# A change to a kernel

A Trainium2 kernel in raw Bass. Each change is traced through the code before it is run; then its result is given, and at the end why.

## The inputs

From the reference program:

~~~python
D_MODEL = 1024
BATCH = 1
SEQ = 512
DEPTH = 1
DEC_BATCH = 1
DEC_SEQ = 64
PAST_LEN = 512
CHUNK = 64
SSM_WIDTH = D_MODEL
SSM_GROUP = 16
SSM_GROUPS = SSM_WIDTH // SSM_GROUP
SSM_STATE = 64
N_HEADS = 16
HEAD_DIM = 64
N_KV_HEADS = 4
Q_PER_KV = N_HEADS // N_KV_HEADS
ATT_WIDTH = N_HEADS * HEAD_DIM
KV_WIDTH = N_KV_HEADS * HEAD_DIM
WINDOW = 128
WIN_CHUNKS = WINDOW // CHUNK
N_MEM = 256
X_HEADS = 4
X_HEAD_DIM = D_MODEL // X_HEADS
X_WIDTH = X_HEADS * X_HEAD_DIM
D_FF = 4 * D_MODEL
EPS = 1e-6
NEG_INF = -1e30
OFF_Q = SSM_WIDTH
OFF_K = OFF_Q + ATT_WIDTH
OFF_V = OFF_K + KV_WIDTH
OFF_GS = OFF_V + KV_WIDTH
OFF_GA = OFF_GS + D_MODEL
IN_WIDTH = OFF_GA + D_MODEL
kernel_name = "hybrid_s5_swa_streaming_step"
~~~

The reference program's inputs, by name, type and shape:

~~~text
x_prompt: float32 [1, 512, 1024]
x_sample: float32 [1, 64, 1024]
mem_prompt: float32 [1, 256, 1024]
cache_win_k: float32 [1, 1, 128, 4, 64]
cache_win_v: float32 [1, 1, 128, 4, 64]
state_ssm_re: float32 [1, 1, 64, 64]
state_ssm_im: float32 [1, 1, 64, 64]
cache_mem_k: float32 [1, 1, 256, 4, 256]
cache_mem_v: float32 [1, 1, 256, 4, 256]
norm_mix_pre: float32 [1, 1024]
norm_mix_post: float32 [1, 1024]
w_in: float32 [1, 1024, 4608]
ssm_a_re: float32 [1, 64, 64]
ssm_a_im: float32 [1, 64, 64]
ssm_log_dt: float32 [1, 64]
ssm_b_re: float32 [1, 64, 64, 16]
ssm_b_im: float32 [1, 64, 64, 16]
ssm_c_re: float32 [1, 64, 16, 64]
ssm_c_im: float32 [1, 64, 16, 64]
ssm_d: float32 [1, 1024]
w_glu: float32 [1, 1024, 1024]
attn_sinks: float32 [1, 16]
p_ssm: float32 [1, 1024, 1024]
p_att: float32 [1, 1024, 1024]
w_out: float32 [1, 1024, 1024]
norm_x_pre: float32 [1, 1024]
norm_x_post: float32 [1, 1024]
norm_mem: float32 [1, 1024]
w_xq: float32 [1, 1024, 1024]
w_xk: float32 [1, 1024, 1024]
w_xv: float32 [1, 1024, 1024]
w_xo: float32 [1, 1024, 1024]
norm_ff_pre: float32 [1, 1024]
norm_ff_post: float32 [1, 1024]
w_ff1: float32 [1, 1024, 4096]
w_ff2: float32 [1, 4096, 1024]
~~~

## The kernel

This version passes the check below. Parts that the changes do not touch are left out, as marked.

~~~python
import math
from contextlib import ExitStack
import concourse.bass as bass
from concourse import mybir
F32 = mybir.dt.float32
F32R = mybir.dt.float32r
I32 = mybir.dt.int32
ACT = mybir.ActivationFunctionType
ALU = mybir.AluOpType
AX = mybir.AxisListType
P = 128
D = 1024
KT = D // P
TP, TS = 512, 64
TT = TP + TS
HT = TT // 2
EPS = 1e-6
NMEM = 256
CH = 64
NKV, HD = 4, 64
KV = NKV * HD
PAIRS = 32
SB = 4
NB = TT // SB
NBP = TP // SB
PB = 4
MAGIC = 1.5 * 2.0 ** 23
TWO_PI = 2 * math.pi
# ... lines 29 to 31 left out
T_Z, T_PATT, T_GLU, T_PSSM, T_WOUT = 0, 36, 44, 52, 60
T_XK, T_XV, T_XQ, T_XO, T_FF = 68, 76, 84, 92, 100
QUARTERS = 4
T_END = T_FF + 16 * QUARTERS
AHEAD = 3
SSM_SLABS = {m: list(range(12 + 3 * m, 15 + 3 * m)) for m in range(8)}
G_MIX_PRE, G_MIX_POST, G_X_PRE, G_X_POST, G_MEM, G_FF_PRE, G_FF_POST, G_D = range(8)
VEC_ROWS = ("norm_mix_pre", "norm_mix_post", "norm_x_pre", "norm_x_post", "norm_mem", "norm_ff_pre", "norm_ff_post",
            "ssm_d")
class Chain:
    def __init__(self, eng, sem):
        self.eng, self.sem, self.base, self.k, self.i, self.per = eng, sem, 0, 0, None, 0
    def __call__(self, ins):
        self.k += 1
        ins.then_inc(self.sem, 1)
        self.eng.wait_ge(self.sem, self.base + self.k + (0 if self.i is None else self.i * self.per))
    def enter(self, i, first, per):
        self.base += self.k - first * per
        self.k, self.i, self.per, self.first = 0, i, per, first
    def leave(self, end):
        assert self.k == self.per, (self.k, self.per)
        self.base += end * self.per
        self.k, self.i = 0, None
def build(nc, a):
    ds = bass.ds
    ctx = ExitStack()
    with ctx:
        def at(off, name, shape, dt=F32):
            with ExitStack() as s:
                if off:
                    s.enter_context(nc.sbuf_tensor(f"below_{name}", [P, off // 4], F32))
                return s.enter_context(nc.sbuf_tensor(name, shape, dt))
# ... lines 64 to 112 left out
        def nxt(name, shape, dt=F32):
            n = 4
            for s in shape[1:]:
                n *= s
            r = at(off[0], name, shape, dt)
            off[0] += (n + 31) // 32 * 32
            return r
# ... lines 120 to 196 left out
        gp = ctx.enter_context(nc.psum_tensor("gp", [P, 4, 512], F32))
        sp_ = ctx.enter_context(nc.psum_tensor("sp", [P, 4, 512], F32))
        x_copy = nc.dram_tensor("x_scratch", (P, KT * TT), F32).ap()
        gates = nc.dram_tensor("gates_scratch", (16, P, TT), F32).ap()
        def att_slab(k):
            return q4[:, k // 2, :, (k % 2) * CH:(k % 2 + 1) * CH]
# ... lines 203 to 205 left out
        def by_time(ap):
            return ap.rearrange("p (s c) -> p c s", s=SB)
        def sem(name):
            return ctx.enter_context(nc.semaphore(name))
# ... lines 210 to 340 left out
        UNITS = ("h", 0, 1, 2, 3)
# ... lines 342 to 344 left out
        PAIR = {"g0": gp[:, 0:2], "g1": gp[:, 2:4], "s": sp_[:, 2:4]}
        X_TILES = {(0, 4): 0, (1, 2): 1, (1, 5): 2, (2, 2): 3, (2, 5): "h"}
        def o_tile(u, c):
            return oh[:, c, :] if u == "h" else oT[:, u, 512 * c:512 * c + 512]
        def s_tile(u):
            return s1h[:] if u == "h" else s1[:, u, :]
        row_ps = [sp_[:, 0:2], sp_[:, 2:4], gp[:, 2:4], sp_[:, 0:2], sp_[:, 2:4]]
        IN_X0, IN_ATT, IN_Y, IN_Y2, IN_MIX, IN_X1, IN_X2, IN_FF = (8 * n for n in range(8))
        N_RAW = 16
        ACT_BEFORE = {T_Z: 0, T_PATT: 36, T_GLU: 36, T_PSSM: 44, T_WOUT: 44, T_XK: 52, T_XQ: 68}
        DVE_BEFORE = {T_Z: 0, T_PATT: 0, T_GLU: 8, T_PSSM: 8, T_WOUT: 16, T_XK: 16, T_XQ: 16, T_XO: 24, T_FF: 32}
        TG = 96
        NTG = TT // TG
        ADDS = {1: 0, 2: 7, 3: 14, 5: 21}
        XD = {1: 0, 3: 8, 5: 16}
        SUM_BANK = {1: 0, 2: 0, 3: 2, 4: 2, 5: 2}
        SQUARES = {1: 0, 2: 8, 3: 16, 4: 24, 5: 32}
        block = ctx.enter_context(nc.Block())
        @block.sync
        def _(sp):
            def load_w(t, s, src):
                if not isinstance(t, int) or t >= 2:
                    sp.wait_ge(wl_done, t - 1)
                sp.dma_start(wraw[s][:], src).then_inc(w_loaded[s], 16)
# ... lines 369 to 396 left out
            for t0, name in ((T_PATT, "p_att"), (T_GLU, "w_glu"), (T_PSSM, "p_ssm"), (T_WOUT, "w_out"), (T_XK, "w_xk"),
                             (T_XV, "w_xv"), (T_XQ, "w_xq"), (T_XO, "w_xo")):
                for j in range(8):
                    load_w(t0 + j, j % 2, w_of[name][:, :, j * P:(j + 1) * P])
                    if t0 == T_PATT and j >= 3:
                        load_gate = j - 3
                        if load_gate == 0:
# ... lines 404 to 410 left out
                        sp.dma_start(gate[:, load_gate % 2], gates[8 + load_gate]).then_inc(gate_loaded[load_gate % 2], 16)
                    if t0 == T_GLU and j < 7:
                        n = 5 + j
                        sp.wait_ge(gsig_ready, n - 1)
                        sp.dma_start(gate[:, n % 2], gates[8 + n if n < 8 else n - 8]).then_inc(gate_loaded[n % 2], 16)
                    if (t0 == T_PSSM and j >= 6) or (t0 == T_WOUT and j < 2):
                        n = (6 + j if t0 == T_PSSM else 14 + j)
                        sp.wait_ge(gsig_ready, n - 1)
                        sp.dma_start(gate[:, n % 2], gates[n - 8]).then_inc(gate_loaded[n % 2], 16)
                    if t0 == T_WOUT and j in (0, 3):
                        i = j // 3
                        if i == 1:
                            sp.wait_ge(memr_used, 1)
                        sp.dma_start(memr[:], a["mem_prompt"][0, i * P:(i + 1) * P, :]).then_inc(mem_loaded[i], 16)
                    if t0 == T_XO and j == 5:
                        sp.wait_ge(gemm_done, T_XO + 1)
                        sp.dma_start(gff[:], a["norm_ff_post"][0].partition_broadcast(P)).then_inc(gff_loaded, 16)
                    if t0 == T_XK and j == 4:
                        sp.wait_ge(gemm_done, T_XK)
                        sp.dma_start(smk[:], a["cache_mem_k"][0, 0].rearrange("(m p) h d -> p m (h d)", p=P)).then_inc(smk_loaded, 16)
# ... lines 431 to 450 left out
        def _(pool):
# ... lines 452 to 463 left out
            def bk(ap, shape):
                return ap.unsqueeze(len(ap.shape)).broadcast_to(shape)
            def phase_args(m):
                sh = [P, PB, NB]
                th = bk(thl[:, 0, ds(PB * m, PB)], sh)
                tl = bk(thl[:, 1, ds(PB * m, PB)], sh)
                ci = cidx[:].unsqueeze(1).broadcast_to(sh)
                e0 = earg[:, 0].rearrange("p (j c) -> p j c", j=PB)
                e1 = earg[:, 1].rearrange("p (j c) -> p j c", j=PB)
                g.tensor_tensor(e1, ci, tl, ALU.mult)
                seq(g.tensor_tensor(e0, ci, th, ALU.mult))
                pool.wait_ge(turns_ready, m + 1)
                seq(g.tensor_tensor(e0, e0, turns[:], ALU.subtract))
                g.tensor_tensor(e0, e0, e1, ALU.add).then_inc(earg_ready, 1)
# ... lines 478 to 509 left out
            def e_table(m):
                if m >= 2:
                    pool.wait_ge(h_ready, m - 1)
                pool.wait_ge(trig_ready, m + 1)
                e0 = earg[:, 0].rearrange("p (j c) -> p j c", j=PB)
                e1 = earg[:, 1].rearrange("p (j c) -> p j c", j=PB)
                g.tensor_tensor(ei[m % 2][:], e0, e1, ALU.mult).then_inc(e_ready, 1)
                pool.wait_ge(e_ready, m + 1)
# ... lines 518 to 547 left out
            def add_square(n, k):
                pool.wait_ge(sq_ready, SQUARES[n] + k + 1)
                g.tensor_tensor(acc[:], acc[:], sq[:, k % 2], ALU.add).then_inc(sq_used, 1)
                pool.wait_ge(sq_used, ADDS[n] + k)
            def add_x(first, k):
                pool.wait_ge(x_part, first + k + 1)
                g.tensor_tensor(x[:, k, :], x[:, k, :], raw[:, k % 2, :], ALU.add).then_inc(x_done, 1)
# ... lines 555 to 566 left out
            def gain(u, c):
                if c == 0:
                    pool.wait_ge(ssq_ready, u + 1)
                else:
                    pool.wait_ge(ff2_evac, 37 + u)
                g.tensor_tensor(o_tile(u, c), o_tile(u, 0) if c == 0 else s_tile(u), gff[:, 512 * c:512 * c + 512], ALU.mult) \
                 .then_inc(gained, 1)
            pool.wait_ge(gff_loaded, 16)
            for c in range(2):
                for u in range(4):
                    gain(u, c)
                    if c and u == 2:
                        pool.wait_ge(th_ready, 1)
                        y = oh[0:TS].rearrange("p c x -> p (c x)")
                        g.tensor_tensor(y, y, xT[0:TS, 4, :], ALU.add).then_inc(yh_ready, 1)
        @block.scalar
        def _(act):
            seq = Chain(act, act_seq)
            s_ = nc.scalar
            def split_h(t, j):
                w, s = j % 2, j % 4
                act.wait_ge(w_loaded[w], 8 * (t - w) + 16)
                if not isinstance(t, int) or t >= 4:
                    act.wait_ge(gemm_done, t - 3)
                s_.activation(wH[s][:], wraw[w][:], ACT.Copy).then_inc(wh_done, 1)
            def result(j):
                return gp[:, 2 * (j % 2):2 * (j % 2) + 2, 0:HT]
            def halves(ap):
                return ap.rearrange("p (h c) -> p h c", h=2)
# ... lines 596 to 600 left out
            def row_root(i):
                n = tok[i][1]
                act.wait_ge(x_loaded[i], 16)
                seq(s_.activation(xsq[i][0:n, :], xin[0:n, i, :], ACT.Square, accum_out=xss[0:n, 0, i:i + 1]))
                s_.activation(xss[0:n, 1, i:i + 1], xss[0:n, 0, i:i + 1], ACT.Sqrt, bias=eps[0:n, 0:1], scale=1.0 / D) \
                  .then_inc(xr_ready, 1)
            def row_h(i):
                t0, n = tok[i]
                act.wait_ge(xnt_ps, i + 1)
                last = s_.activation(aH[:, :, t0:t0 + n].rearrange("p (b k) q -> p b k q", b=2),
                                     row_ps[i].rearrange("p b (k q) -> p b k q", k=4)[:, :, :, 0:n], ACT.Copy)
                last.then_inc(xh_done, 1) if i < 4 else last.then_inc(in_h, KT)
# ... lines 613 to 624 left out
            def square(n, src, k):
                if k == 0:
                    if n > 1:
                        act.wait_ge(sum_ps, n - 1)
                    s_.activation(acc[:], src, ACT.Square).then_inc(sq_ready, 1)
                else:
                    if k > 2:
                        act.wait_ge(sq_used, ADDS[n] + k - 2)
                    s_.activation(sq[:, k % 2], src, ACT.Square).then_inc(sq_ready, 1)
            def square_for_pe(src, k):
                if k >= 2:
                    act.wait_ge(x4_used, k - 1)
                s_.activation(sq[:, k % 2], src, ACT.Square).then_inc(sq_ready, 1)
            def root(n):
                act.wait_ge(sum_ps, n)
                s_.activation(rms[0:TG, 0, 0:NTG], sp_[0:TG, SUM_BANK[n], HT:HT + NTG], ACT.Sqrt, bias=eps[0:TG, 0:1], scale=1.0 / D) \
                  .then_inc(root_ready, 1)
            def keep_rstd(n, i):
                act.wait_ge(rstd_ps, n)
                s_.activation(halves(rs[:]), sp_[:, 0:2, 0:HT], ACT.Copy).then_inc(rs_ready, 1)
            def cut_x(gain, k):
                s_.activation(aH[:, k, :], x[:, k, :], ACT.Copy, scale=gains[:, 8 * gain + k:8 * gain + k + 1]).then_inc(in_h, 1)
            n_raw = [0]
            def cut_h(dst, src):
                n_raw[0] += 1
                act.wait_ge(raw_ready, n_raw[0])
                s_.activation(dst, src, ACT.Copy).then_inc(in_h, 1)
# ... lines 652 to 668 left out
            def whole_turns(m):
                act.wait_ge(earg_ready, m) if m else act.wait_ge(thl_ready, 1)
                for j in range(PB):
                    last = s_.activation(turns[:, j, :], cidx[:], ACT.Identity, bias=magic[:, 0:1],
                                         scale=thl[:, 0, PB * m + j:PB * m + j + 1])
                seq(last)
                s_.activation(turns[:], turns[:], ACT.Identity, bias=magic[:, 1:2]).then_inc(turns_ready, 1)
            def trig(m):
                act.wait_ge(earg_ready, m + 1)
                if m >= 2:
                    act.wait_ge(h_ready, m - 1)
                for j in range(PB):
                    s_.activation(rho[m % 2][:, j, :], cmask[:], ACT.Copy, scale=thl[:, 2, PB * m + j:PB * m + j + 1])
                seq(s_.activation(earg[:, 1], earg[:, 0], ACT.Abs))
                s_.activation(er[m % 2][:].rearrange("p j c -> p (j c)"), earg[:, 1], ACT.Sin, scale=-TWO_PI, bias=halfpi[:, 0:1])
                s_.activation(earg[:, 1], earg[:, 1], ACT.Sin, scale=-math.pi, bias=halfpi[:, 0:1])
                s_.activation(earg[:, 0], earg[:, 0], ACT.Sin, scale=math.pi).then_inc(trig_ready, 1)
# ... lines 686 to 722 left out
            def xt_copy(m):
                act.wait_ge(tab_ps, m + 1)
                s_.activation(xt[:].rearrange("p c (a s) q -> p (c a) (s q)", a=2), sp_[:, :, 0:2 * P], ACT.Copy).then_inc(xtab_cp, 1)
                if m >= 2:
                    act.wait_ge(y_ps, m - 1)
                s_.activation(toep[m % 2][:].rearrange("p (b c) -> p b c", b=2), sp_[:, 0:2, T0:T0 + 64], ACT.Copy).then_inc(toep_cp, 1)
            def evac_gate(t, j, n):
                act.wait_ge(gemm_done, t + 1)
                if not isinstance(n, int) or n >= 2:
                    act.wait_ge(gate_stored[j % 2], 8 * (n - j % 2))
                s_.activation(halves(sq[:, j % 2]), result(j), ACT.Copy).then_inc(evac_act, 1)
                act.wait_ge(evac_act, t + 1)
                act.dma_start(gates[ds(n, 1)].rearrange("o p c -> p (o c)"), sq[:, j % 2]).then_inc(gate_stored[j % 2], 16)
            def z_out(t):
                if t < 20:
                    evac_z(t, t)
                else:
                    evac_gate(t, t, t - 20)
            def ssm_step(m):
                for i, t in enumerate(SSM_SLABS[m]):
                    split_h(t + AHEAD, t + AHEAD)
                    z_out(t)
                    if i == 0 and m < 6:
                        whole_turns(m + 2)
                    if i == 1 and m < 7:
                        xt_copy(m + 1)
                if m < 6:
                    trig(m + 2)
# ... lines 751 to 777 left out
            def soften(n, b, c0, half):
                if half == 0:
                    act.wait_ge(m_ready, n + 1)
                for i in range(4 * half, 4 * half + 4):
                    last = s_.activation(sc[b][:, i, c0:192], sc[b][:, i, c0:192], ACT.Exp, bias=negm[:, b, i:i + 1],
                                         accum_out=den[:, b, i:i + 1])
                if half:
                    last.then_inc(p_ready, 1)
                    s_.activation(esink[:, b, :], esink[:, b, :], ACT.Exp).then_inc(es_ready, 1)
            def band_step(n, b, wide=True, c0=0):
                for h in range(2):
                    if wide:
                        act.wait_ge(pt_ps, 2 * n + h + 1)
                        s_.activation(pta[b][:, 4 * h:4 * h + 4, :],
                                      sp_[:, 0, :].rearrange("p (i c) -> p i c", i=4), ACT.Copy).then_inc(pta_cp, 1)
                    if c0 is not None:
                        soften(n + 1, 1 - b, c0, h)
                act.wait_ge(inv_ps, n + 1)
                if not isinstance(n, int) or n:
                    act.wait_ge(att_done, n)
                s_.activation(inv[:].rearrange("p r c -> p (r c)"), sp_[:, 3, :], ACT.Copy).then_inc(inv_cp, 1)
# ... lines 799 to 822 left out
            def gate_sig(n):
                act.wait_ge(gate_loaded[n % 2], 16 * (n // 2 + 1))
                if n >= 2:
                    act.wait_ge(evac_dve, n - 1)
                s_.activation(gsig[:, n % 2], gate[:, n % 2], ACT.Sigmoid).then_inc(gsig_ready, 1)
# ... lines 828 to 850 left out
            def mem_norm(i):
                act.wait_ge(mem_loaded[i], 16)
                if i == 1:
                    act.wait_ge(mm_ps, 1)
                seq(s_.activation(memn[:], memr[:], ACT.Square, accum_out=memss[:, i:i + 1]))
                s_.activation(memss[:, 2 + i:3 + i], memss[:, i:i + 1], ACT.Sqrt, bias=eps[:, 0:1], scale=1.0 / D) \
                  .then_inc(mn_ready, 1)
            def mem_cut(i):
                act.wait_ge(mm_ps, i + 1)
                for k in range(KT):
                    last = s_.activation(mmH[:, k, i * P:(i + 1) * P], sp_[:, 2 + k // 4, (k % 4) * P:(k % 4 + 1) * P],
                                         ACT.Copy, scale=gains[:, 8 * G_MEM + k:8 * G_MEM + k + 1])
                last.then_inc(mmh_done, 1)
# ... lines 864 to 875 left out
            def evac_mem(t, j):
                act.wait_ge(gemm_done, t + 1)
                if t >= T_XV + 2:
                    act.wait_ge(kvt_ps, t - T_XK - 1)
                dst = mkT[:, j, :] if t < T_XV else mvT[:, j % 2, :]
                s_.activation(dst, gp[:, 2 * (j % 2), 0:NMEM], ACT.Copy).then_inc(evac_act, 1)
# ... lines 882 to 902 left out
            def cross_soft(i):
                n = tok[i][1]
                act.wait_ge(xm_ready, i + 1)
                if i >= 2:
                    act.wait_ge(xpt_ps, 2 * i - 2)
                for h in range(4):
                    last = s_.activation(pc[i % 2][0:n, h, :], gp[0:n, 2 * (i % 2) + h // 2, (h % 2) * NMEM:(h % 2 + 1) * NMEM],
                                         ACT.Exp, bias=negm[0:n, i % 2, h:h + 1], scale=1.0 / 16,
                                         accum_out=den[0:n, i % 2, h:h + 1])
                last.then_inc(xp_ready, 1)
# ... lines 913 to 942 left out
            def square_unit(u, c):
                if u == "h":
                    act.wait_ge(fold_ps, c + 1)
                    return s_.activation(dump[0:TS, 5 * c + 4, :], sp_[0:TS, 2 + c, :], ACT.Square, accum_out=tst[0:TS, c, 4:5])
                act.wait_ge(ff2_evac, 32 + 5 * c + u)
                return s_.activation(dump[:, 5 * c + u, :], o_tile(u, 0) if c == 0 else s_tile(u), ACT.Square,
                                     accum_out=tst[:, c, u:u + 1])
            def root_unit(i, n):
                s_.activation(tst[0:n, 3, i:i + 1], tst[0:n, 1, i:i + 1], ACT.Sqrt, bias=tst[0:n, 2, i:i + 1], scale=1.0 / D) \
                  .then_inc(root5_ready, 1)
            def x_copy_tok(u, n):
                act.wait_ge(xtok_ps, n + 1)
                if u == "h":
                    s_.activation(xT[0:TS, 4, :].rearrange("p (b c) -> p b c", b=2), sp_[0:TS, 0:2, :], ACT.Copy).then_inc(xtok_cp, 1)
                else:
                    s_.activation(xT[:, u, :].rearrange("p (b c) -> p b c", b=2), sp_[:, 0:2, :], ACT.Copy).then_inc(xtok_cp, 1)
# ... lines 959 to 987 left out
        def _(dve):
            seq = Chain(dve, dve_seq)
            v = nc.vector
            def split_l(t, j):
                w, s = j % 2, j % 4
                dve.wait_ge(wh_done, t + 1)
                v.tensor_tensor(wL[s][:], wraw[w][:], wH[s][:], ALU.subtract).then_inc(wl_done, 1)
            def result(j):
                return gp[:, 2 * (j % 2):2 * (j % 2) + 2, 0:HT]
            def halves(ap):
                return ap.rearrange("p (h c) -> p h c", h=2)
            n_in = [0]
            def cut_l(dst, src, h):
                n_in[0] += 1
                dve.wait_ge(in_h, n_in[0])
                v.tensor_tensor(dst, src, h, ALU.subtract).then_inc(in_l, 1)
# ... lines 1004 to 1008 left out
            def row_scale(i):
                n = tok[i][1]
                dve.wait_ge(xr_ready, i + 1)
                seq(v.reciprocal(xss[0:n, 2, i:i + 1], xss[0:n, 1, i:i + 1]))
                if i >= 2:
                    dve.wait_ge(xnt_ps, i - 1)
                if i == 0:
                    dve.wait_ge(gmix_loaded, 16)
                v.scalar_tensor_tensor(xn[0:n, i % 2], xin[0:n, i], xss[0:n, 2, i:i + 1], gmix[0:n], ALU.mult, ALU.mult) \
                 .then_inc(xnt_ready, 1)
            def row_l(i):
                t0, n = tok[i]
                dve.wait_ge(xh_done, i + 1) if i < 4 else dve.wait_ge(in_h, KT)
                c = slice(t0, t0 + n)
                last = v.tensor_tensor(aL[:, :, c].rearrange("p (b k) q -> p b k q", b=2),
                                       row_ps[i].rearrange("p b (k q) -> p b k q", k=4)[:, :, :, 0:n],
                                       aH[:, :, c].rearrange("p (b k) q -> p b k q", b=2), ALU.subtract)
                last.then_inc(xl_done, 1) if i < 4 else last.then_inc(in_l, KT)
# ... lines 1027 to 1042 left out
            def inverse(n):
                dve.wait_ge(root_ready, n)
                v.reciprocal(rms[0:TG, 1, 0:NTG], rms[0:TG, 0, 0:NTG]).then_inc(rinv_ready, 1)
            def scaled(n, gain, k):
                return v.scalar_tensor_tensor(halves(raw[:, k % 2, :]), halves(o[:, k, :]),
                                              gains[:, 8 * gain + k:8 * gain + k + 1], sp_[:, 0:2, 0:HT], ALU.mult, ALU.mult)
            def cut_x(gain, k):
                n_in[0] += 1
                dve.wait_ge(in_h, n_in[0])
                v.scalar_tensor_tensor(aL[:, k, :], x[:, k, :], gains[:, 8 * gain + k:8 * gain + k + 1], aH[:, k, :],
                                       ALU.mult, ALU.subtract).then_inc(in_l, 1)
            def post_norm(n, gain):
                inverse(n)
                dve.wait_ge(rstd_ps, n)
                for k in range(KT):
                    seq(scaled(n, gain, k))
                    v.tensor_tensor(x[:, k, :], x[:, k, :], raw[:, k % 2, :], ALU.add).then_inc(x_done, 1)
            def post_norm_with_pool(n, gain, pre, between=None):
                inverse(n)
                dve.wait_ge(rstd_ps, n)
                for k in range(KT):
                    if k >= 2:
                        dve.wait_ge(x_done, XD[n] + k - 1)
                    scaled(n, gain, k).then_inc(x_part, 1)
                    if between:
                        between(k)
                    if k:
                        cut_x(pre, k - 1)
                cut_x(pre, KT - 1)
            def d(i):
                return dz[:, i]
            def tt(out, x0, x1, op):
                seq(v.tensor_tensor(out, x0, x1, op))
# ... lines 1076 to 1145 left out
            def b4(ap, m):
                return ap[:, ds(PB * m, PB)].unsqueeze(2)
# ... lines 1148 to 1182 left out
            def y_out(m):
                dve.wait_ge(y_ps, m + 1)
                u = z[:, m, :].rearrange("p (s c) -> p s c", s=SB)
                v.scalar_tensor_tensor(u, u, gains[:, 8 * G_D + m:8 * G_D + m + 1], y_slot, ALU.mult, ALU.add).then_inc(y_evac, 1)
            def ssm_step(m):
                t0 = SSM_SLABS[m][0] + AHEAD
                turn_in(m)
                split_l(t0, t0)
                scan_and_turn(m)
                split_l(t0 + 1, t0 + 1)
                split_l(t0 + 2, t0 + 2)
# ... lines 1194 to 1275 left out
            def mem_scale(i):
                dve.wait_ge(mn_ready, i + 1)
                seq(v.reciprocal(memss[:, 4 + i:5 + i], memss[:, 2 + i:3 + i]))
                v.tensor_scalar(memn[:], memr[:], memss[:, 4 + i:5 + i], None, ALU.mult).then_inc(memr_used, 1)
            def mem_cut(i):
                dve.wait_ge(mmh_done, i + 1)
                for k in range(KT):
                    c = slice(i * P, (i + 1) * P)
                    last = v.scalar_tensor_tensor(mmL[:, k, c], sp_[:, 2 + k // 4, (k % 4) * P:(k % 4 + 1) * P],
                                                  gains[:, 8 * G_MEM + k:8 * G_MEM + k + 1], mmH[:, k, c],
                                                  ALU.mult, ALU.subtract)
                last.then_inc(mml_done, 1)
# ... lines 1288 to 1293 left out
            def kv_out(i):
                dve.wait_ge(kvt_ps, i + 1)
                dst = mk if i < 8 else mv
                v.tensor_copy(dst[:, :, (i % 8) * P:(i % 8 + 1) * P],
                              sp_[:, 2 + i % 2, 0:2 * P].rearrange("p (m c) -> p m c", m=2)).then_inc(kvt_cp, 1)
            split_l(T_XK + 3, 3)
            def beside_post(k):
                split_l(T_XK + k + 1 + AHEAD, k + 1 + AHEAD)
                if k:
                    kv_out(k - 1)
# ... lines 1304 to 1317 left out
            def cross_max(i):
                n = tok[i][1]
                dve.wait_ge(xs_ps, i + 1)
                if i:
                    dve.wait_ge(xm_ready, i)
                if i >= 2:
                    dve.wait_ge(xp_ready, i - 1)
                ps = gp[0:n, 2 * (i % 2):2 * (i % 2) + 2, :].rearrange("p b (h c) -> p b h c", h=2)
                seq(v.reduce_max(mxw[0:n, 0:4].rearrange("p (b h) -> p b h", b=2), ps, axis=AX.X))
                v.tensor_scalar(negm[0:n, i % 2, 0:4], mxw[0:n, 0:4], -1.0 / 16, None, ALU.mult).then_inc(xm_ready, 1)
            def cross_norm(i):
                n = tok[i][1]
                dve.wait_ge(xp_ready, i + 1)
                seq(v.reciprocal(rden[0:n, i % 2, 0:4], den[0:n, i % 2, 0:4]))
                p = pc[i % 2][0:n]
                v.tensor_tensor(p, p, rden[0:n, i % 2, 0:4].unsqueeze(2).broadcast_to([n, 4, NMEM]), ALU.mult) \
                 .then_inc(xn_ready, 1)
# ... lines 1335 to 1356 left out
            def pair(q, j):
                return PAIR[FF1_PAIR[q][j]][:, :, 0:HT]
            def evac_unit(q, c, n):
                u = UNITS[n]
                if n < 4:
                    dve.wait_ge(unit_ps, 8 * q + 4 * c + n + 1)
                else:
                    dve.wait_ge(gemm_done, T_FF + 16 * q + 8 + 4 * c + 4)
                dst = s_tile(u) if q == 3 and c == 1 else o_tile(u, c)
                if q == 0:
                    v.tensor_copy(dst, FF2_BANK[c][u]).then_inc(ff2_evac, 1)
                else:
                    v.tensor_tensor(dst, o_tile(u, c), FF2_BANK[c][u], ALU.add).then_inc(ff2_evac, 1)
            def finish_unit(u, roots):
                dve.wait_ge(root5_ready, roots)
                if u == "h":
                    seq(v.reciprocal(tst[0:TS, 4, 4:5], tst[0:TS, 3, 4:5]))
                    v.scalar_tensor_tensor(oh[0:TS], sp_[0:TS, 2:4, :], tst[0:TS, 4, 4:5],
                                           gff[0:TS].rearrange("p (c x) -> p c x", c=2), ALU.mult, ALU.mult).then_inc(th_ready, 1)
                else:
                    seq(v.reciprocal(tst[:, 4, u:u + 1], tst[:, 3, u:u + 1]))
                    dve.wait_ge(gained, 5 + u)
                    v.scalar_tensor_tensor(oT[:, u, :], oT[:, u, :], tst[:, 4, u:u + 1], xT[:, u, :], ALU.mult, ALU.add) \
                     .then_inc(y_ready, 1)
# ... lines 1381 to 1383 left out
            for q in range(QUARTERS):
# ... lines 1385 to 1395 left out
                for j in range(8):
                    t = T_FF + 8 + 16 * q + j
                    if q < QUARTERS - 1 or j + AHEAD < 8:
                        split_l(t + AHEAD, j + AHEAD)
                    if j == 3 or (j == 7 and q < QUARTERS - 1):
                        for n in range(5):
                            evac_unit(q, j // 4, n)
# ... lines 1403 to 1416 left out
        def _(pe):
            mm = nc.tensor.matmul
            tr = nc.tensor.transpose
            def gemm(t, j, xh, xl, free, ready=None, cols=((0, HT), (HT, HT)), middle=None):
# ... lines 1421 to 1424 left out
                for k in range(KT):
                    if middle and k == KT // 2:
                        middle()
                    if ready is not None:
                        pe.wait_ge(in_l, ready + k + 1)
                    for w, y in ((wH[s], xh), (wH[s], xl), (wL[s], xh)):
                        for h, (c0, n) in enumerate(cols):
                            last = mm(gp[:, b + h, 0:n], w[:, k, :], y[:, k, c0:c0 + n],
                                      start=(k == 0 and w is wH[s] and y is xh),
                                      stop=(k == KT - 1 and w is wL[s]))
                last.then_inc(gemm_done, 1)
            def first_slabs(h):
                for t in range(2):
# ... lines 1438 to 1440 left out
                    for k in range(KT):
                        if h == 0 and k == 4:
                            turn_rows(3 + t)
                        for w, y in ((wH[t], aH), (wH[t], aL), (wL[t], aH)):
                            last = mm(gp[:, 2 * h + t, 0:n], w[:, k, :], y[:, k, c0:c0 + n],
                                      start=(k == 0 and w is wH[t] and y is aH), stop=(k == KT - 1 and w is wL[t]))
                    if h:
                        last.then_inc(gemm_done, 1)
            def turn_rows(i):
                t0, n = tok[i]
                pe.wait_ge(xnt_ready, i + 1)
                if i >= 3:
                    pe.wait_ge(xl_done, i - 2)
                for k in range(KT):
                    last = tr(row_ps[i][:, k // 4, (k % 4) * P:(k % 4) * P + n], xn[0:n, i % 2, k * P:(k + 1) * P],
                              ident[0:n, 0:n])
                last.then_inc(xnt_ps, 1)
# ... lines 1458 to 1464 left out
            def sums(n):
                pe.wait_ge(sq_used, ADDS[n] + KT - 1)
                for i in range(NTG):
                    last = mm(sp_[0:TG, SUM_BANK[n], HT + i:HT + i + 1], acc[:, i * TG:(i + 1) * TG], ones[:, 0:1], start=True, stop=True)
                last.then_inc(sum_ps, 1)
            def sum_on_pe(n, k):
                pe.wait_ge(sq_ready, SQUARES[n] + k + 1)
                for i in range(NTG):
                    last = mm(sp_[0:TG, SUM_BANK[n], HT + i:HT + i + 1], sq[:, k % 2, i * TG:(i + 1) * TG], ones[:, 0:1],
                              start=(k == 0 and i == 0), stop=(k == KT - 1 and i == NTG - 1), skip_group_check=True)
                last.then_inc(x4_used, 1) if k < KT - 1 else last.then_inc(sum_ps, 1)
            def spread(n):
                pe.wait_ge(rinv_ready, n)
                for i in range(NTG):
                    last = mm(sp_[:, i // 3, (i % 3) * TG:(i % 3 + 1) * TG], rms[0:TG, 1, i:i + 1].broadcast_to([TG, P]),
                              ident[0:TG, 0:TG], start=True, stop=True)
                last.then_inc(rstd_ps, 1)
            def z_slab(t, j, ready=None):
                free = (evac_act, 2 if t == 2 else t - 1)
                gemm(t, j, aH, aL, free, ready, ((0, 256), (256, 320)) if isinstance(t, int) and 8 <= t < 16 else ((0, HT), (HT, HT)))
            for t in range(8):
                if t >= 2:
# ... lines 1487 to 1540 left out
            def inputs(m):
                pe.wait_ge(xtab_cp, m + 1)
                pe.wait_ge(toep_cp, m + 1)
                pe.wait_ge(evac_act, 8)
                for c in range(2):
                    for q in range(SB):
                        for j in range(PB):
                            r = slice(32 * j, 32 * j + 32)
                            last = mm(sp_[:, j, c * NB:(c + 1) * NB], xt[r, c, q, :], z[r, m, q * NB:(q + 1) * NB],
                                      start=(q == 0), stop=(q == SB - 1), tile_position=(32 * j, 0))
                last.then_inc(v_ps, 1)
# ... lines 1552 to 1556 left out
                def y(q, j):
                    return sp_[32 * j:32 * j + 32, q, Y0:Y0 + NB]
# ... lines 1559 to 1576 left out
            def band_scores(n, b, c0, keys):
                pe.wait_ge(kx_ready, 4 if n == 8 else 2)
                if n >= 1:
                    pe.wait_ge(s_read, n)
                for kv in range(4):
                    for par in range(2):
                        r = slice(64 * par, 64 * par + 64)
                        i = 4 * par + kv
                        last = mm(gp[:, i // 2, (i % 2) * 192 + c0:(i % 2) * 192 + 192],
                                  q4[r, kv, n], keys(kv, par)[r], start=True, stop=True)
                last.then_inc(s_ps, 1)
            def k_keys(n, c0):
                c = slice(CH * n - 2 * CH + c0, CH * n + CH)
                return lambda kv, par: (z[:, 16 + kv // 2, c] if kv % 2 == par else kx[:, kv // 2, c])
            def sample_keys(kv, par):
                return (ks if kv % 2 == par else ksx)[:, kv // 2, :]
            def ssm_step(m):
                a, b, c = SSM_SLABS[m]
                z_slab(a, a)
                if m:
                    outputs(m - 1)
                z_slab(b, b)
                if m < 7:
                    table(m + 1)
                z_slab(c, c)
                if m < 7:
                    inputs(m + 1)
# ... lines 1604 to 1606 left out
            for i in range(9):
                if i % 2 == 0 and i >= 8:
                    pe.wait_ge(va_cp, i // 2 - 3)
                n = P if i < 8 else TS
# ... lines 1611 to 1627 left out
            def spread_inverse(n, b):
                pe.wait_ge(rden_ready, n + 1)
                if n >= 1:
                    pe.wait_ge(att_done, n)
                for kv in range(4):
                    for par in range(2):
                        i = 4 * par + kv
                        last = mm(sp_[64 * par:64 * par + 64, 3, kv * P:(kv + 1) * P], rden[:, b, i:i + 1].broadcast_to([P, HD]),
                                  ident[:], start=True, stop=True, tile_position=(0, 64 * par))
                last.then_inc(inv_ps, 1)
            def band_step(n, b, wide, narrow, v_wide, v_narrow, scores):
                pe.wait_ge(p_ready, n + 1)
                if narrow and n >= 2:
                    pe.wait_ge(ptb_cp, n - 1)
                for h in range(2):
                    if h and scores:
                        scores()
                    if wide and (n > 1 or h):
                        pe.wait_ge(pta_cp, 2 * n - 2 + h)
                    for kv in (2 * h, 2 * h + 1):
# ... lines 1648 to 1660 left out
                for piece in (("wide",) if wide else ()) + (("narrow",) if narrow else ()):
# ... lines 1662 to 1664 left out
                        pe.wait_ge(ptb_cp, max(n, 1))
                    for kv in range(4):
                        c = slice(kv * HD, (kv + 1) * HD)
                        for par in range(2):
                            dst = sp_[64 * par:64 * par + 64, 2, kv * P:(kv + 1) * P]
                            st = dict(start=(kv == 0 and (piece == "wide" or not wide)),
                                      stop=(kv == 3 and (piece == "narrow" or not narrow)), skip_group_check=True)
                            if piece == "wide":
                                last = mm(dst, v_wide(c), pta[b][:, 2 * kv + par, :], tile_position=(0, 64 * par), **st)
                            else:
                                r = slice(64 * par, 64 * par + 64)
                                last = mm(dst, v_narrow(c, par), ptb[b][r, kv, :], tile_position=(64 * par, 64 * par), **st)
                last.then_inc(o_ps, 1)
            def v_pair(n):
                return lambda c: vp[:, n, c]
            def v_one(n):
                return lambda c, par: vp[64:128, n - 1 if n else 8, c] if par else vp[0:64, n, c]
            band_scores(1, 1, 64, k_keys(1, 64))
            pe.wait_ge(y_evac, 9)
            for w in range(2):
                for c in range(2):
                    last = tr(sp_[0:PAIRS, w, c * P:(c + 1) * P], fin[:, c, :, w], ident[:])
            last.then_inc(va_ps, 1)
            pe.wait_ge(va_cp, 7)
            band_step(0, 0, False, True, None, v_one(0), lambda: band_scores(2, 0, 0, k_keys(2, 0)))
            band_step(1, 1, True, False, v_pair(0), None, lambda: band_scores(3, 1, 0, k_keys(3, 0)))
            for n in range(2, 6):
                band_step(n, n % 2, True, True, v_pair(n - 2), v_one(n),
                          lambda: band_scores(n + 2, n % 2, 0, k_keys(n + 2, 0)))
            band_step(6, 0, True, True, v_pair(4), v_one(6), lambda: band_scores(8, 0, 0, sample_keys))
            band_step(7, 1, True, True, v_pair(5), v_one(7), None)
            band_step(8, 0, True, True, lambda c: cv[:, c], v_one(8), None)
            for j in range(8):
                free = (s_read, 9) if j < 2 else (evac_dve, j - 1)
                gemm(T_PATT + j, j, aH, aL, free, IN_ATT if j == 0 else None)
            for j in range(8):
                free = (evac_dve, 8 + j - 1) if j < 2 else (evac_act, ACT_BEFORE[T_GLU] + j - 1)
                gemm(T_GLU + j, j, bH, bL, free, IN_Y if j == 0 else None)
            for j in range(8):
                free = (evac_act, ACT_BEFORE[T_PSSM] + j - 1) if j < 2 else (evac_dve, 8 + j - 1)
                gemm(T_PSSM + j, j, aH, aL, free, IN_Y2 if j == 0 else None)
            def mem_turn(i):
                pe.wait_ge(memr_used, i + 1)
                if i:
                    pe.wait_ge(mml_done, i)
                for k in range(KT):
                    last = tr(sp_[:, 2 + k // 4, (k % 4) * P:(k % 4 + 1) * P], memn[:, k * P:(k + 1) * P], ident[:])
                last.then_inc(mm_ps, 1)
            for j in range(8):
                free = (evac_dve, 16 + j - 1) if j < 2 else (evac_act, ACT_BEFORE[T_WOUT] + j - 1)
                gemm(T_WOUT + j, j, bH, bL, free, IN_MIX if j == 0 else None)
                if j in (1, 4):
                    mem_turn(j // 3)
            def kv_turn(i):
                pe.wait_ge(evac_act, ACT_BEFORE[T_XK] + i + 1)
                if i >= 2:
                    pe.wait_ge(kvt_cp, i - 1)
                src = mkT[:, i, :] if i < 8 else mvT[:, i % 2, :]
                for m in range(2):
                    last = tr(sp_[:, 2 + i % 2, m * P:(m + 1) * P], src[:, m * P:(m + 1) * P], ident[:])
                last.then_inc(kvt_ps, 1)
            pe.wait_ge(mml_done, 2)
            for j in range(16):
                gemm(T_XK + j, j, mmH, mmL, (evac_act, ACT_BEFORE[T_XK] + j - 1), None, ((0, NMEM),),
                     (lambda: kv_turn(j - 1)) if j else None)
                if j in (0, 12):
                    sums(1 if j == 0 else 2)
                if j in (1, 13):
                    spread(1 if j == 1 else 2)
            kv_turn(15)
            pe.wait_ge(smk_loaded, 16)
            for i in range(4):
                if i < 2:
                    pe.wait_ge(kvt_cp, 15 + i)
                else:
                    pe.wait_ge(smk_cp, i - 1)
                for k in range(2):
                    for m in range(2):
                        c = (2 * i + k) * P
                        last = tr(sp_[:, 2 + i % 2, (2 * k + m) * P:(2 * k + m + 1) * P], smk[:, m, c:c + P], ident[:])
                last.then_inc(smk_ps, 1)
            for j in range(8):
                free = (evac_act, ACT_BEFORE[T_XQ] + j - 1) if j < 2 else (evac_dve, DVE_BEFORE[T_XQ] + j - 1)
                gemm(T_XQ + j, j, aH, aL, free, IN_X1 if j == 0 else None)
            def cross_scores(i):
                t0, n = tok[i]
                keys = mkT if i < 4 else smkT
                if i < 2:
                    pe.wait_ge(evac_dve, DVE_BEFORE[T_XO])
                else:
                    pe.wait_ge(xp_ready, i - 1)
                for h in range(4):
                    for d in range(2):
                        last = mm(gp[0:n, 2 * (i % 2) + h // 2, (h % 2) * NMEM:(h % 2 + 1) * NMEM],
                                  xq[:, 2 * h + d, t0:t0 + n], keys[:, 2 * h + d, :], start=(d == 0), stop=(d == 1))
                last.then_inc(xs_ps, 1)
            def cross_mix(i):
                n = tok[i][1]
                vals = mv if i < 4 else smv
                pe.wait_ge(xn_ready, i + 1)
                for half in range(2):
                    if i:
                        pe.wait_ge(xpt_cp, 2 * i - 1 + half)
                    for h in range(2):
                        for m in range(2):
                            last = tr(sp_[:, half, (2 * h + m) * P:(2 * h + m) * P + n],
                                      pc[i % 2][0:n, 2 * half + h, m * P:(m + 1) * P], ident[0:n, 0:n])
                    last.then_inc(xpt_ps, 1)
                if i < 3:
                    cross_scores(i + 2)
                pe.wait_ge(xpt_cp, 2 * i + 2)
                if i:
                    pe.wait_ge(ca_l, i)
                for k in range(KT):
                    for m in range(2):
                        last = mm(sp_[:, 2 + k // 4, (k % 4) * P:(k % 4) * P + n], vals[:, m, k * P:(k + 1) * P],
                                  ptc[:, k // 2, m, 0:n], start=(m == 0), stop=(m == 1))
                last.then_inc(xo_ps, 1)
            pe.wait_ge(smk_cp, 4)
            pe.wait_ge(smv_loaded, 16)
            cross_scores(0)
            cross_scores(1)
            for i in range(5):
                cross_mix(i)
            pe.wait_ge(ca_l, 5)
            pe.wait_ge(xp_ready, 5)
            for j in range(8):
                free = None if j < 2 else (evac_dve, DVE_BEFORE[T_XO] + j - 1)
                gemm(T_XO + j, j, aH, aL, free)
            sums(3)
            spread(3)
            EV = DVE_BEFORE[T_FF]
            def parts(q, j, ks):
                t = T_FF + 16 * q + j
                s, d = j % 4, PAIR[FF1_PAIR[q][j]]
                for k in ks:
                    for w, y in ((wH[s], aH), (wH[s], aL), (wL[s], aH)):
                        for h in range(2):
                            last = mm(d[:, h, 0:HT], w[:, k, :], y[:, k, h * HT:(h + 1) * HT],
                                      start=(k == 0 and w is wH[s] and y is aH),
                                      stop=(k == KT - 1 and w is wL[s]))
                if ks[-1] == KT - 1:
                    last.then_inc(gemm_done, 1)
            def begin(q, j):
                pe.wait_ge(wl_done, T_FF + 16 * q + j + 1)
                p = FF1_PAIR[q][j]
                before = [i for i in range(j) if FF1_PAIR[q][i] == p]
                if before:
                    pe.wait_ge(evac_dve, EV + 8 * q + before[-1] + 1)
                elif q == 0:
                    pe.wait_ge(evac_dve, EV)
                else:
                    pe.wait_ge(ff2_evac, 10 * (q - 1) + {"s": 5, "g0": 7, "g1": 9}[p])
            def turn_x(u, n):
                pe.wait_ge(rs_ready, 2)
                if n:
                    pe.wait_ge(xtok_cp, n)
                t0, n = (TP, TS) if u == "h" else (u * P, P)
                for k in range(KT):
                    last = tr(sp_[0:n, k // 4, (k % 4) * P:(k % 4 + 1) * P], x[:, k, t0:t0 + n], ident[:])
                last.then_inc(xtok_ps, 1)
            def ff1(q):
                for j in range(2):
                    begin(q, j)
                for k in range(KT):
                    if q == 0:
                        pe.wait_ge(in_l, IN_X2 + k + 1)
                    for j in range(2):
                        parts(q, j, [k])
                    if q == 0:
                        sum_on_pe(4, k)
                if q == 0:
                    spread(4)
                for j in range(2, 8):
                    if (q, j) in X_TILES:
                        if q:
                            pe.wait_ge(ff2_evac, 10 * q)
                        turn_x(X_TILES[q, j], list(X_TILES).index((q, j)))
                    begin(q, j)
                    parts(q, j, range(KT))
            def fold_rows(c):
                pe.wait_ge(fold_ready, 1)
                pe.wait_ge(ff2_evac, 35 if c == 0 else 36)
                mm(sp_[0:TS, 2 + c, :], fold[:, 0:TS], oh[:, 0, :] if c == 0 else s1h[:], start=True, stop=True).then_inc(fold_ps, 1)
            def ff2(q, c):
                if c == 0:
                    pe.wait_ge(evac_dve, EV + 8 * q + 7)
                    if q:
                        pe.wait_ge(ff2_evac, 10 * q)
                    pe.wait_ge(xtok_cp, (1, 3, 5, 5)[q])
                else:
                    pe.wait_ge(evac_dve, EV + 8 * q + 8)
                    pe.wait_ge(ff2_evac, 10 * q + 2)
                for i in range(4):
                    t = T_FF + 16 * q + 8 + 4 * c + i
                    s = (4 * c + i) % 4
                    pe.wait_ge(wl_done, t + 1)
                    order = [(kk, n) for kk in range(2) for n in range(5)] if i < 3 else [(kk, n) for n in range(5) for kk in range(2)]
                    for kk, n in order:
                        k, u = 2 * i + kk, UNITS[n]
                        if q == 3 and (c, i, n, kk) in ((1, 0, 0, 1), (1, 3, 4, 0)):
                            fold_rows(c if i else 0)
                        if c == 0 and (n == 0 or i == 3):
                            pe.wait_ge(in_l, IN_FF + 8 * q + k + 1)
                        if u == "h":
                            passes = [(fH[:, k, TP:TT + TS], w) for w in (wH[s], wL[s])]
                        else:
                            c0 = slice(u * P, (u + 1) * P)
                            passes = [(fH[:, k, c0], wH[s]), (fH[:, k, c0], wL[s]), (fL[:, k, c0], wH[s])]
                        for m, (y, w) in enumerate(passes):
                            wk = w[:].rearrange("p k c -> p (k c)")[:, 512 * kk:512 * kk + 512]
                            last = mm(FF2_BANK[c][u], y, wk, start=(k == 0 and m == 0), stop=(k == KT - 1 and m == len(passes) - 1))
                        if k == KT - 1:
                            if n < 4:
                                last.then_inc(unit_ps, 1)
                    last.then_inc(gemm_done, 1)
            for q in range(QUARTERS):
                ff1(q)
                for c in range(2):
                    ff2(q, c)
_INS = ["x_prompt", "x_sample", "mem_prompt", "cache_win_k", "cache_win_v", "state_ssm_re", "state_ssm_im",
        "cache_mem_k", "cache_mem_v", "norm_mix_pre", "norm_mix_post", "w_in", "ssm_a_re", "ssm_a_im", "ssm_log_dt",
        "ssm_b_re", "ssm_b_im", "ssm_c_re", "ssm_c_im", "ssm_d", "w_glu", "attn_sinks", "p_ssm", "p_att", "w_out",
        "norm_x_pre", "norm_x_post", "norm_mem", "w_xq", "w_xk", "w_xv", "w_xo", "norm_ff_pre", "norm_ff_post",
        "w_ff1", "w_ff2"]
_OUTS = [("y_prompt", (1, 512, 1024)), ("y_sample", (1, 64, 1024)), ("win_k_prompt", (1, 1, 128, 4, 64)),
         ("win_v_prompt", (1, 1, 128, 4, 64)), ("ssm_re_prompt", (1, 1, 64, 64)), ("ssm_im_prompt", (1, 1, 64, 64)),
         ("mem_k_prompt", (1, 1, 256, 4, 256)), ("mem_v_prompt", (1, 1, 256, 4, 256)),
         ("win_k_sample", (1, 1, 128, 4, 64)), ("win_v_sample", (1, 1, 128, 4, 64)),
         ("ssm_re_sample", (1, 1, 64, 64)), ("ssm_im_sample", (1, 1, 64, 64))]
def kernel(**inputs):
    import concourse.bacc as bacc
    import numpy as np
    from concourse.bass_utils import run_bass_kernel_spmd
    nc = bacc.Bacc("TRN2", target_bir_lowering=False, num_devices=1)
    arrays, aps = {}, {}
    for name in _INS:
        arr = np.ascontiguousarray(inputs[name])
        arrays[f"in_{name}"] = arr
        aps[name] = nc.dram_tensor(f"in_{name}", arr.shape, mybir.dt.from_np(arr.dtype), kind="ExternalInput").ap()
    for name, shape in _OUTS:
        aps[name] = nc.dram_tensor(f"out_{name}", shape, F32, kind="ExternalOutput").ap()
    build(nc, aps)
    r = run_bass_kernel_spmd(nc, [arrays], core_ids=[0])
    return tuple(r.results[0][f"out_{name}"] for name, _ in _OUTS)
~~~

## The check

Each version is built for the chip and then run in the instruction-level simulator with its race detector on. The run must end, and the outputs must be finite and agree with the reference within bounds. A version can fail by a data race, a semaphore race, a deadlock, NaN or inf, wrong values, a read of memory that it has not written, or a refusal by the build. The simulator fills memory that was never written with NaN and refuses most reads of bytes that still belong to an earlier tile. The race detector takes semaphore waits and drains, with what follows from them, as order. Queue order serves between TensorE's matmuls and transposes, except in the row-tile case below; on another engine it does not order a compute instruction's write after an earlier compute instruction's read, whatever the distance. It also counts as data races, when nothing orders them, two engines on one PSUM bank and 32-partition quadrant, reads included; two matmuls from different row tiles of one tiling mode into one bank and quadrant; and two Pool instructions in which different Q7 cores both read or both write the same 16 partitions, the cores being counted from each operand's start partition. A wait on an engine's compute instruction covers its earlier compute instructions. Most reads of SBUF or PSUM bytes last written under another tensor's name are refused, padding included.

## Change 1, to the kernel above

~~~diff
--- before.py
+++ after.py
@@ -1862,7 +1862,7 @@
                     order = [(kk, n) for kk in range(2) for n in range(5)] if i < 3 else [(kk, n) for n in range(5) for kk in range(2)]
                     for kk, n in order:
                         k, u = 2 * i + kk, UNITS[n]
-                        if q == 3 and (c, i, n, kk) in ((1, 0, 0, 1), (1, 3, 4, 0)):
+                        if q == 3 and (c, i, n, kk) in ((1, 1, 0, 0), (1, 3, 4, 0)):
                             fold_rows(c if i else 0)
                         if c == 0 and (n == 0 or i == 3):
                             pe.wait_ge(in_l, IN_FF + 8 * q + k + 1)
~~~

### Trace

1. The diff has one hunk, in `ff2`. The tuple that triggers `fold_rows` for q == 3 changes from `(1, 0, 0, 1)` to `(1, 1, 0, 0)`, in the order `(c, i, n, kk)`. The second tuple `(1, 3, 4, 0)` stays. The argument line `fold_rows(c if i else 0)` is unchanged. The hunk touches PSUM `sp_[0:TS, 2 + c, :]`, the sources `oh[:, 0, :]` and `s1h[:]`, and the semaphores `fold_ready`, `ff2_evac` and `fold_ps`.

2. Which call does each trigger make? Before the change, the first trigger had i = 0, so `c if i else 0` gave 0. The call was `fold_rows(0)`: it waits `ff2_evac` >= 35 and folds `oh[:, 0, :]` into bank 2. The second had i = 3, so it gave c = 1: `fold_rows(1)`, waiting for 36 and folding `s1h`. After the change the first trigger has i = 1, and the expression yields c = 1. Both triggers now call `fold_rows(1)`, and `fold_rows(0)` is never issued. The change is therefore more than a shift in position.

3. When is the new trigger met? For q = 3, c = 1, i = 0 the order is kk 0 with n 0..4, then kk 1 with n 0..4; no tuple matches, and k takes 0 and 1. At i = 1, PE first passes `pe.wait_ge(wl_done, t + 1)` for t = T_FF + 48 + 8 + 4 + 1. The first pair is (kk, n) = (0, 0), which matches. PE issues `fold_rows(1)` before any matmul with k = 2.

4. What does that call wait for? `pe.wait_ge(fold_ready, 1)`, whose producer is in lines left out, then `pe.wait_ge(ff2_evac, 35 if c == 0 else 36)` with c = 1, so 36.

5. How is `ff2_evac` counted? `evac_unit` adds one per call, five per (q, c). Quarters 0 to 2 give 30, matching the constant `10 * q` for q = 3. At q = 3, j = 3, the loop `for n in range(5)` calls `evac_unit(3, 0, n)` and gives 31 to 35. Increment 36 has to come from the (3, 1) evacuations, of which n = 0 is unit "h". The readers' constants agree: `square_unit` waits `32 + 5 * c + u`, which is 37 for c = 1, u = 0, and `gain` waits `37 + u`. So 36 is `evac_unit(3, 1, 0)`. The DVE line that calls it is among lines left out, but the wait inside the function is printed.

6. Could that evacuation run while PE stands at i = 1? Its n is 0, below 4, so it executes `dve.wait_ge(unit_ps, 8 * q + 4 * c + n + 1)` = 24 + 4 + 0 + 1 = 29. The increment of `unit_ps` is guarded by `if k == KT - 1: if n < 4:`, with k = 7, that is i = 3 and kk = 1. Each (q, c) supplies four. Up to and including (3, 0), seven groups have supplied 28. The 29th comes from the matmul of (3, 1) at i = 3, n = 0, kk = 1.

7. Does anything else let PE go on? The wait sits in PE's own stream, in front of every matmul of i = 1, 2 and 3. The 29th `unit_ps` increment lies behind it, and the 36th `ff2_evac` increment waits on that one. Other (3, 1) evacuations give no way out: n = 1 to 3 wait `unit_ps` 30 to 32, and n = 4 waits `gemm_done` of T_FF + 48 + 8 + 4 + 4, raised only after i = 3. Whatever their order, none can complete first. The cycle is closed: PE waits on DVE, and DVE waits on a later PE matmul.

8. Is the old placement of the second trigger free of this? At i = 3 the order is n outer, kk inner, so (n, kk) = (4, 0) follows n = 0 to 3 with kk = 1; `unit_ps` has reached 32 and the wait for 36 can be met. The contrast confirms that 36 is only reachable in i = 3.

9. Remaining places: with `fold_rows(0)` gone, bank `sp_[0:TS, 2]` would never receive the folded first half, and `square_unit("h", 0)`, waiting `fold_ps` >= 1, would be released by the fold of the other half. ACT would read `sp_[0:TS, 2, :]` with old contents, giving wrong values. That lies beyond the stall. The first stages up to q = 3, c = 1, i = 0 issue the same instructions as before, and no access gains a new partner ahead of the stall.

10. Weighing: the circular wait of step 7 holds on every schedule, because it rests on PE program order and on the counts 28 against 29 and 35 against 36. The wrong first-half fold is a second fault that is never reached. The forecast is that PE stops in `fold_rows(1)` at c = 1, i = 1 of the last quarter, and the run ends as a deadlock.

Verdict before the run: it deadlocks (chance of passing: 2 in 100).

### Result

The version deadlocked.

~~~text
DeadlockException: Deadlock detected!
simulate(): machine quiescent with 53 timeline(s) still parked — deadlock:
  core 0 I-13637: parked on SemWait { wait: SyncWait { sync_type: semaphore, id: 226, ant_name: Some("ff2_evac"), wait_mode: sem_ge_imm, wait_value: Some(36), wait_reg: None }, receive_overhead_ns: 29 }
  core 0 I-136
~~~

## Trying a fix

Steps 2 and 7 found this fault: the parked `ff2_evac` wait, value 36, is PE's in `fold_rows(1)` at `(1, 1, 0, 0)`. The moved trigger must issue `fold_rows(0)`, so the argument has to follow the two trigger positions, i 1 and 3, not i being nonzero.

~~~diff
--- before.py
+++ after.py
@@ -1864,5 +1864,5 @@
                         k, u = 2 * i + kk, UNITS[n]
                         if q == 3 and (c, i, n, kk) in ((1, 1, 0, 0), (1, 3, 4, 0)):
-                            fold_rows(c if i else 0)
+                            fold_rows(i // 3)
                         if c == 0 and (n == 0 or i == 3):
                             pe.wait_ge(in_l, IN_FF + 8 * q + k + 1)
~~~

`fold_rows(i // 3)` gives 0 at i = 1 and 1 at i = 3. The first fold then waits for 35, raised by the (3, 0) evacuations, whose matmuls PE has already issued. `fold_ps` still counts the halves in order and both banks are filled. The risk is a left-out wait for the first fold ahead of work that slab i = 1 needs; the printed DVE splits for that slab precede the evacuations, so it looks small. Chance of passing: 94 in 100.

The patched version passed the check.

The run confirms that the stall is gone and that the outputs agree with the reference, so both folds deliver their halves; the patched version was not run on a chip. The patch cures the fault, adds no wait and keeps the moved trigger, giving up nothing of the change. The forecast guessed at left-out waits for the first fold, and the passing run shows none that blocks the slab of i = 1.

## Why change 1 failed

A wait cannot be met by work queued behind it on the same engine, nor by another engine's work that itself waits for such work, as DVE's evacuation does here; the rule follows from the code, where each engine takes its own stream in order. Before the change the early trigger stood at i = 0, where `c if i else 0` happened to select the first half. A chip would hang too: the Trainium skill's page "Debugging Trainium Hangs" lists an unsatisfiable set of semaphore waits as a usual cause.

The trace in hindsight. The forecast was right. Step 2 decided it by evaluating the unchanged argument at i = 1, and steps 4 to 7 closed the cycle; these steps hold when recounted. Step 5 noted that the DVE call for (3, 1) is left out, but the printed waits in `evac_unit` carry the argument. Step 9 is wrong where it says that the same instructions are issued up to c = 1, i = 0 of the last quarter: before the change PE issued `fold_rows(0)` within i = 0, at (kk, n) = (1, 0), and after it that call is gone, which does not alter the verdict. The second fault in step 9, the missing `fold_rows(0)`, was not run, since the stall comes first; the patched version does not have it, because its i = 1 call passes 0.

To carry over. When a trigger condition moves to another loop index, re-evaluate every argument computed from that index, then check that the wait it selects can be met without anything queued behind it on the waiting engine, directly or through another engine.
